# A change to a kernel

A Trainium2 kernel in raw Bass. Each change is traced through the code before it is run; then its result is given, and at the end why.

## The inputs

From the reference program:

~~~python
D_MODEL = 1024
BATCH = 1
SEQ = 1024
DEPTH = 1
DEC_BATCH = 8
DEC_SEQ = 4
PAST_LEN = 8192
PAGE_SIZE = 128
D_CONV = D_MODEL // 2
D_POOL = D_MODEL - D_CONV
D_MIX = D_CONV + D_POOL
CONV_WIDTH = 31
CONV_CTX = CONV_WIDTH - 1
CONV_HEADS = 8
POOL_WINDOWS = (2, 4, 8, 16)
N_POOL_GROUPS = len(POOL_WINDOWS)
POOL_GROUP = D_POOL // N_POOL_GROUPS
POOL_CTX = max(POOL_WINDOWS) - 1
N_MEM = 256
X_HEADS = 4
X_HEAD_DIM = D_MODEL // X_HEADS
D_FF = 4 * D_MODEL
LN_EPS = 1e-5
DN_ALPHA = (2.0 * DEPTH) ** 0.25
DN_BETA = (8.0 * DEPTH) ** -0.25
kernel_name = "hybrid_conv_pool_xattn_decoder_step"
_drawn_inputs = setup_inputs
def setup_inputs(seed: int = 0) -> dict:
    key = jax.random.key(seed)
    ks = iter(jax.random.split(key, 40))
    nrm = lambda shape, scale: jax.random.normal(next(ks), shape, jnp.float32) * scale
    d_in = 2 * D_CONV + D_POOL
    return {
        "x_prompt": nrm((BATCH, SEQ, D_MODEL), 1.0),
        "x_sample": nrm((DEC_BATCH, DEC_SEQ, D_MODEL), 1.0),
        "mem_prompt": nrm((BATCH, N_MEM, D_MODEL), 1.0),
        "cache_mem_k": nrm((DEPTH, DEC_BATCH, N_MEM, X_HEADS, X_HEAD_DIM), 1.0),
        "cache_mem_v": nrm((DEPTH, DEC_BATCH, N_MEM, X_HEADS, X_HEAD_DIM), DN_BETA),
        "state_conv": nrm((DEPTH, DEC_BATCH, CONV_CTX, D_CONV), 0.5),
        "state_pool": nrm((DEPTH, DEC_BATCH, POOL_CTX, D_POOL), 1.0),
        "w_in": nrm((DEPTH, D_MODEL, d_in), D_MODEL ** -0.5),
        "b_in": nrm((DEPTH, d_in), 0.02),
        "conv_w": nrm((DEPTH, CONV_WIDTH, D_CONV), CONV_WIDTH ** -0.5),
        "conv_b": nrm((DEPTH, D_CONV), 0.02),
        "gn_g": 1.0 + nrm((DEPTH, D_CONV), 0.02),
        "gn_b": nrm((DEPTH, D_CONV), 0.02),
        "pool_w": nrm((DEPTH, N_POOL_GROUPS, POOL_GROUP, POOL_GROUP), POOL_GROUP ** -0.5),
        "pool_scale": 1.0 + nrm((DEPTH, D_POOL), 0.1),
        "w_out": nrm((DEPTH, D_MIX, D_MODEL), D_MIX ** -0.5 * DN_BETA),
        "ln1_g": 1.0 + nrm((DEPTH, D_MODEL), 0.02),
        "ln1_b": nrm((DEPTH, D_MODEL), 0.02),
        "xq_w": nrm((DEPTH, D_MODEL, D_MODEL), D_MODEL ** -0.5),
        "xk_w": nrm((DEPTH, D_MODEL, D_MODEL), D_MODEL ** -0.5),
        "xv_w": nrm((DEPTH, D_MODEL, D_MODEL), D_MODEL ** -0.5 * DN_BETA),
        "xo_w": nrm((DEPTH, D_MODEL, D_MODEL), D_MODEL ** -0.5 * DN_BETA),
        "ln2_g": 1.0 + nrm((DEPTH, D_MODEL), 0.02),
        "ln2_b": nrm((DEPTH, D_MODEL), 0.02),
        "w1": nrm((DEPTH, D_MODEL, D_FF), D_MODEL ** -0.5),
        "b1": nrm((DEPTH, D_FF), 0.02),
        "w2": nrm((DEPTH, D_FF, D_MODEL), D_FF ** -0.5 * DN_BETA),
        "b2": nrm((DEPTH, D_MODEL), 0.02),
        "ln3_g": 1.0 + nrm((DEPTH, D_MODEL), 0.02),
        "ln3_b": nrm((DEPTH, D_MODEL), 0.02),
    }
def setup_inputs(seed=0):
    import zlib
    import numpy as np
    out = dict(_drawn_inputs(seed))
    spreads = {}
    factors = {'b_in': 2.689,
     'conv_b': 6.293,
     'gn_g': 21.4,
     'gn_b': 22.128,
     'ln1_g': 2.729,
     'ln1_b': 2.741,
     'ln2_g': 2.706,
     'ln2_b': 2.747,
     'b1': 4.62,
     'b2': 18.826,
     'ln3_g': 7.581,
     'ln3_b': 8.015,
     'pool_scale': 3.84}
    for name, (base, spread) in spreads.items():
        noise = np.random.default_rng([zlib.crc32(name.encode()), seed]).standard_normal(out[name].shape)
        drawn = base * np.exp(spread * noise) if base else spread * noise
        out[name] = __import__('jax').numpy.asarray(drawn.astype(out[name].dtype))
    for name, factor in factors.items():
        out[name] = (out[name] * factor).astype(out[name].dtype)
    return out
~~~

## The kernel

This version passes the check below. Parts that the changes do not touch are left out, as marked.

~~~python
from contextlib import ExitStack
import concourse.bass as bass
from concourse import mybir
P = 128
D = 1024
NB = D // P
TP = 1024
SB, ST = 8, 4
TS = SB * ST
T = TP + TS
D_CONV = 512
CB = D_CONV // P
# ... lines 13 to 16 left out
PCTX = 15
NMEM = 256
HEADS = 4
FF = 4096
FFG = 4
GB = FF // P // FFG
ALPHA = 2.0 ** 0.25
SCALE = 256.0 ** -0.5
EPS = 1e-5
CHUNKS = ((0, 384), (384, 768), (768, 1056))
# ... lines 27 to 30 left out
SLAB = NB * P
# ... lines 32 to 34 left out
DPEXT = ST + PCTX
BLK = 2 * T
S_IN, S_K, S_V, S_E1, S_E2, S_XQ, S_XO, S_FF = 0, 12, 20, 28, 32, 36, 44, 54
VALUE, GATE, POOLED = (0, 2, 6, 10), (1, 3, 7, 11), (9, 8, 5, 4)
POOL_BANKS = (2, 5, 0, 3)
MEM_SLABS = S_E1 - S_K
NSLAB = S_FF + FFG * 2 * GB
GROWS = 3 * 2 * CB
# ... lines 43 to 51 left out
CHUNK_OF = [0, 0, 0, 1, 1, 1, 2, 2]
SIX = {b: 1 for b in range(6)}
LN_MEAN = {6: 2, 7: 1}
def times(n, banks):
# ... lines 56 to 62 stand in the diff
def mapped(banks):
    return {ATT_BANKS[b]: n for b, n in banks.items()}
ONE_BANK = ({0: 4, 3: 4}, (0, 3))
HALVES = (times(4, SIX), (5,))
# ... lines 67 to 78 left out
for _g in range(FFG):
    STAGES += [(f"W1{_g}", *LINEAR), (f"W2{_g}", *LINEAR)]
STAGES += [("C3", LN_MEAN, ()), ("T3", SIX, ())]
FREED, FILLED = {}, {}
_n, _f = {b: 0 for b in range(8)}, {b: 0 for b in range(8)}
for _name, _uses, _silent in STAGES:
    FREED[_name], FILLED[_name] = dict(_n), dict(_f)
# ... lines 86 to 88 left out
def decoder_step(nc, xT, memT, slabs, pool_w, params, consts, conv_state, pool_state, dec_kv,
# ... lines 90 to 95 left out
    BASE = 16512
    O_XH = BASE
    O_XL = O_XH + NB * T * 4
    O_Q = O_XL + NB * T * 4
    O_W = O_Q + NB * BLK * 4
    O_KV = O_W + 6 * SLAB * 4
# ... lines 102 to 105 left out
    def at(name, shape, dt, offset):
        return nc.alloc_sbuf_tensor_at(name, shape, dt, offset=offset)
    xh = at("x_high", [P, NB, T], f32r, O_XH)
    xl = at("x_low", [P, NB, T], f32r, O_XL)
    xf = at("x_full", [P, NB, T], f32, O_XL)
# ... lines 111 to 114 left out
    raw = at("w_raw", [P, 2, SLAB], f32, O_W)
    raw_slots = [raw[:, b, :].rearrange("p (a n) -> p a n", a=2) for b in range(2)]
    wh = at("w_high", [P, 2, SLAB], f32r, O_W + 2 * SLAB * 4)
    wl = at("w_low", [P, 2, SLAB], f32r, O_W + 4 * SLAB * 4)
# ... lines 119 to 140 left out
    acc = at("ffn_sum", [P, NB, T], f32, O_KV)
    relu = at("relu", [P, 2, T], f32, O_KV + NB * T * 4)
    s3 = at("ln3_scratch", [P, 4, T], f32, O_XH)
    par = at("params", [P, NPAR], f32, O_PAR)
    con = at("consts", [P, NCONST], f32, O_CON)
    out_high = at("w_out_high", [P, 2, SLAB], f32r, O_Q + CB * BLK * 4)
    out_low = at("w_out_low", [P, 2, SLAB], f32r, O_Q + CB * BLK * 4 + 2 * SLAB * 4)
# ... lines 148 to 153 stand in the diff
    inv128, inv64, ident = con[:, 0:P], con[:, P:2 * P], con[:, 2 * P:3 * P]
    def col(name, i=0, n=1):
        c = COLS[name] + i
        return par[:, c:c + n] if isinstance(c, int) else par[:, bass.ds(c, n)]
    ps = [ctx.enter_context(nc.psum_tensor(f"bank{b}", [P, 512], f32)) for b in range(6)]
# ... lines 159 to 161 left out
    def sem(name):
        if name not in sems:
            sems[name] = ctx.enter_context(nc.semaphore(name))
        return sems[name]
    full = [sem(f"bank_full{b}") for b in range(8)]
    free = [sem(f"bank_free{b}") for b in range(8)]
    split_done, used = sem("split_done"), sem("slab_used")
    class Own:
        def __init__(self, eng, name):
            self.eng, self.sem, self.n = eng, sem(name), 0
        def done(self, ins):
            ins.then_inc(self.sem, 1)
            self.n += 1
            return self.n
        def wait(self, n=None):
            self.eng.wait_ge(self.sem, self.n if n is None else n)
        def link(self, ins):
            self.done(ins)
            self.wait()
# ... lines 181 to 189 left out
    def over_blocks(ap, n=NB):
        return ap.unsqueeze(1).broadcast_to([P, n, ap.shape[-1]])
    def slab_arrived(eng, stage, n, p, c, i, last=2):
        b = 3 * p + c
        if c == last:
            eng.wait_ge(used, n + 1)
        else:
            eng.wait_ge(full[b], FILLED[stage][b] + i + 1)
        return b
# ... lines 199 to 203 left out
    def _(sp):
# ... lines 205 to 243 left out
        def load_dec(n, used_before):
            if used_before:
                sp.wait_ge(sem("dec_used"), used_before)
            slot = DEC_SLOT[n]
            sp.dma_start(dkv[:, slot].rearrange("p j n -> p (j n)"), dec_kv[n]).then_inc(sem(f"dec_in{slot}"), 16)
        def load_next(n):
            sp.wait_ge(split_done, n - 1)
# ... lines 251 to 256 left out
        sp.wait_ge(full[VALUES[1]], FILLED["ATT"][VALUES[1]] + 8)
        load_dec(10, 0)
        for i in range(4):
            load_next(S_XO + 4 + i)
# ... lines 261 to 272 stand in the diff
            sp.wait_ge(sem(f"conv_out{i}"), 32)
        for g in range(PB):
            sp.wait_ge(sem(f"pool_out{g}"), 32)
    @block.gpsimd
    def _(pool):
        high_done = sem("high_done")
        own = Own(pool, "pool_own")
# ... lines 280 to 282 left out
        def split(n, p, turn, own=0, slots=(wh, wl), freed=None, at=None):
            high, low = slots
            slot = p if at is None else at
            pool.wait_ge(sem(f"raw_in{p}"), 16 * (turn + 1 - own // 4))
            if not (isinstance(n, int) and n < 2):
                pool.wait_ge(used, n - 1 if freed is None else freed)
                pool.sem_inc(sem("slot_turned"), 1)
            pool.tensor_tensor(high[:, slot, :], raw[:, p, :], one, ALU.mult).then_inc(high_done, 1)
            pool.wait_ge(high_done, n + 1 - (S_E1 - 2 if own else 0))
            pool.tensor_tensor(low[:, slot, :], raw[:, p, :], high[:, slot, :].bitcast(f32), ALU.subtract).then_inc(split_done, 1)
        def splits(lo, hi):
            with pool.Fori(lo // 2, hi // 2) as i:
                for p in range(2):
                    split(2 * i + p, p, i, MEM_SLABS if lo >= S_E1 else 0)
# ... lines 297 to 307 stand in the diff
            pool.tensor_tensor(s[:, 1, 0:a], s[:, 1, 0:a], s[:, 3, 0:a], ALU.add).then_inc(sem("ln_sq_used"), 1)
        def square_sum_last(k):
            a, z = CHUNKS[2]
            pool.wait_ge(sem("ln_sq_late"), k + 1)
# ... lines 312 to 314 left out
            pool.tensor_tensor(s[:, 1, a:z], s[:, 1, a:z], s[:, 3, o:o + z - a], ALU.add).then_inc(sem("ln_sq_late_used"), 1)
        def square_sum_6(n, c):
            scr = s3 if n == 3 else s
            a, z = CHUNKS[c]
            pool.wait_ge(sem("ln_sq6"), BY_CHUNK[n] + c + 1)
            pool.tensor_tensor(scr[:, 1, a:z], scr[:, 1, a:z], scr[:, 3, a:z], ALU.add).then_inc(sem("ln_sq6_used"), 1)
        def low(n):
# ... lines 322 to 462 left out
        def ln_low(n, c, lo=0, hi=NB):
# ... lines 464 to 474 left out
        split(36, 0, 18, MEM_SLABS, freed=S_E2 + 1)
        squares_added(2, 3, 5)
        ln_low(1, 0, 4)
        split(37, 1, 18, MEM_SLABS, freed=S_E2 + 2)
# ... lines 479 to 482 left out
        for c, (a, z) in enumerate(CHUNKS):
# ... lines 484 to 487 left out
            for b in range(2):
                ins = pool.tensor_tensor(xf[:, b, a:z], xh[:, b, a:z].bitcast(f32), xl[:, b, a:z].bitcast(f32), ALU.add)
# ... lines 490 to 494 left out
        pool.wait_ge(sem("dec_q_zero"), 1)
        pool.wait_ge(sem("q_low"), 3)
        for h in range(HEADS):
            part = [q[:, 2 * h:2 * h + 2, j, TP:T].bitcast(f32).rearrange("p f (n t) -> p f n t", n=SB) for j in range(2)]
# ... lines 499 to 509 stand in the diff
        for j in range(2, 6):
            split(S_XO + j, j % 2, (S_XO + j) // 2, MEM_SLABS, kept, S_XO, j % 4)
        square_sum_12(1)
        square_sum_12(2)
        split(S_XO + 6, 0, (S_XO + 6) // 2, MEM_SLABS, freed=S_XO + 1)
# ... lines 515 to 529 left out
        split(S_FF, 0, S_FF // 2, MEM_SLABS, kept, S_XO + 5, 2)
        square_sum_last(4)
        split(S_FF + 1, 1, S_FF // 2, MEM_SLABS, kept, S_XO + 6, 3)
        square_sum_last(5)
        square_sum_last(6)
        ln_low(2, 1)
# ... lines 536 to 545 stand in the diff
            if not (isinstance(n, int) and n == 0):
                pe.wait_ge(free[b], n)
        def product(out, w_high, w_low, x_high, x_low, first, last):
            pe.matmul(out, w_high, x_high, start=first, stop=False)
            pe.matmul(out, w_high, x_low, start=False, stop=False)
            return pe.matmul(out, w_low, x_high, start=False, stop=last)
        def slab_chunk(stage, p, c, i, parts, a, z, ready, signal, slots=(wh, wl)):
            b = 3 * p + c
            take(b, FREED[stage][b] + i)
            for k in range(NB):
# ... lines 556 to 558 left out
                high, low = parts(k, a, z)
                last = product(ps[b][:, 0:z - a], slots[0][:, p, w], slots[1][:, p, w], high, low, k == 0, k == NB - 1)
            last.then_inc(signal, 1)
        def slab(stage, n, p, i, parts, chunks=CHUNKS, ready=None):
            pe.wait_ge(split_done, n + 1)
            for c, (a, z) in enumerate(chunks):
                slab_chunk(stage, p, c, i, parts, a, z, ready, used if c == len(chunks) - 1 else full[3 * p + c])
        def pair_by_chunks(stage, n0, ready, i=0, parts=None, slots=(wh, wl), after=None):
            for c, (a, z) in enumerate(CHUNKS):
                for p in range(2):
                    if c == 0:
                        pe.wait_ge(split_done, n0 + p + 1)
                    slab_chunk(stage, p, c, i, parts or x_parts, a, z, ready if p == 0 else None,
# ... lines 572 to 579 stand in the diff
            return xh[:, k, a:z], xl[:, k, a:z]
        def q_parts(k, a, z):
            return q[:, k, 0, a:z], q[:, k, 1, a:z]
        def pairs(stage, n0, lo, hi, parts, chunks=CHUNKS, ready=None):
            with pe.Fori(lo, hi) as i:
                for p in range(2):
                    slab(stage, n0 + 2 * i + p, p, i, parts, chunks, ready)
        def first_pair(stage, n0, parts, chunks=CHUNKS, ready=None):
            for p in range(2):
                slab(stage, n0 + p, p, 0, parts, chunks, ready if p == 0 else None)
# ... lines 590 to 596 left out
        with pe.Fori(0, 4) as i:
            for p in range(2):
                pe.wait_ge(sem("split_half"), 2 * i + p + 1)
                take(3 * p, FREED["K"][3 * p] + i)
                for k in range(NB):
# ... lines 602 to 604 left out
                    last = product(ps[3 * p][:, 0:NMEM], wh[:, p, w], wl[:, p, w], mem[:, 0, k], mem[:, 1, k], k == 0, k == 7)
                last.then_inc(used, 1)
        def pool_map(g):
# ... lines 608 to 610 left out
            for c, (a, z) in enumerate(CHUNKS):
# ... lines 612 to 616 left out
                last = pe.matmul(ps[b][:, 0:zp - a], w, qf[:, CB + g, PCTX + a:PCTX + zp], start=True, stop=True)
# ... lines 618 to 641 left out
        def half_chunk(stage, p, turn, k0, m, c, ready=None, slots=(wh, wl), pivoted=False):
# ... lines 643 to 655 left out
        def half_slab(stage, n, p, turn, k0, blocks=(0, 1), ready=None):
# ... lines 657 to 666 left out
        def gn_variances(i):
# ... lines 668 to 670 left out
            for c, (a, z) in enumerate(CHUNKS):
                row = 2 * (CB * c + i)
                w = col("half", GROWS - 2 - row, GROWS)
                last = pe.matmul(ps[6][0:GROWS, 0:z - a], w, qf[:, i, T + a:T + z], start=(i == 0 and c == 0),
# ... lines 675 to 692 left out
        half_slab("E1C", S_E1 + 3, 1, 0, CB, blocks=(0,))
        pe.wait_ge(sem("gn_select"), 1)
        pe.wait_ge(sem("gn_rstd"), 1)
# ... lines 696 to 710 stand in the diff
            if late:
                pe.wait_ge(sem("ln_d_late"), NB)
            elif n == 1:
                pe.wait_ge(sem("ln1_summed"), 6 * (c + 1))
                pe.wait_ge(sem("ln1_joined"), NB * (c + 1))
            else:
                pe.wait_ge(sem("ln_d7"), BY_CHUNK[n] + c + 1)
            take(c, FREED[f"T{n}"][c])
            pe.matmul(ps[c][:, 0:z - a], inv64, src[:, 0, a:z], start=True, stop=False)
            pe.matmul(ps[c][:, 0:z - a], inv64, xf[:, SECOND[-1] if n == 2 and c == 2 else NB - 1, a:z], start=False, stop=True).then_inc(full[c], 1)
# ... lines 721 to 901 left out
        pe.wait_ge(sem("ln_y"), 1)
# ... lines 903 to 935 left out
        for g in range(FFG):
            n0 = S_FF + g * 2 * GB
            if g == 0:
                pair_by_chunks("W10", n0, x_normed(2), slots=(keep_high[:, 2:4], keep_low[:, 2:4]), after=last_stats(2))
            else:
                first_pair(f"W1{g}", n0, x_parts)
            pairs(f"W1{g}", n0, 1, 4, x_parts)
            def hidden_ready(c, k, g=g):
                if k == 0:
# ... lines 945 to 958 stand in the diff
        for i, (f, a, z) in enumerate(PIECES):
            act.wait_ge(sem(f"x_in{i}"), 16)
            act.copy(xh[:, f, a:z], xf[:, f, a:z]).then_inc(sem("x_high"), 1)
        act.wait_ge(sem("mem_in"), 16)
        act.copy(mem[:, 0], memf[:, 1]).then_inc(sem("mem_high"), 1)
        act.wait_ge(sem("const_in"), 32)
        def in_high(n):
            p = n % 2
            act.wait_ge(sem(f"raw_in{p}"), 16 * (n // 2 + 1))
            act.wait_ge(used, n - 1)
# ... lines 969 to 985 left out
        def pool_inputs(g):
            n = POOLED[g]
            p, turn = n % 2, n // 2
            for c, (a, z) in enumerate(CHUNKS):
                b = slab_arrived(act, "IN", n, p, c, turn)
                zp = min(z, TP)
                ins = act.activation(qf[:, CB + g, PCTX + a:PCTX + zp], ps[b][:, 0:zp - a], ACT.Identity,
                                     bias=col("b_in", 2 * CB + g))
# ... lines 994 to 1115 left out
        def out_high_half(n):
            slot, high = n % 2, wh if n < S_E2 + 2 else out_high
# ... lines 1118 to 1122 left out
        def ln_1():
# ... lines 1124 to 1129 left out
            def square(c, lo, hi):
                a, z = CHUNKS[c]
                for j in range(lo, hi):
                    act.wait_ge(sem("ln1_joined"), NB * c + j + 1)
                    act.activation(squares[:, j, a:z] if j else s[:, 1, a:z], xf[:, j, a:z], ACT.Square)\
                        .then_inc(sem("ln1_squared"), 1)
            mean_square, std, affine = ln_parts(1, s)
# ... lines 1137 to 1140 left out
            for c in (1, 2):
# ... lines 1142 to 1147 left out
                if c == 1:
                    square(c, 5, 7)
                affine(c - 1, 1)
                if c == 1:
                    square(c, 7, NB)
            mean_square(2)
# ... lines 1154 to 1172 stand in the diff
                act.activation(scr[:, 0, a:z], ps[c][:, 0:z - a], ACT.Square).then_inc(sem("ln_mean_sq"), 1)
            def std(c):
                a, z = CHUNKS[c]
                act.wait_ge(sem("ln_var"), 3 * (n - 1) + c + 1)
                y = ps[3 + c][:, 0:z - a]
                act.activation(y, y, ACT.Sqrt, bias=col("eps")).then_inc(sem("ln_std"), 1)
            def affine(c, half):
                a, z = CHUNKS[c]
                for j in range(4 * half, 4 * half + 5):
# ... lines 1182 to 1188 stand in the diff
                        act.copy(xh[:, j - 1, a:z], xf[:, j - 1, a:z]).then_inc(sem("x_norm_high"), 1)
            return mean_square, std, affine
        def ln_chunks(n, scr):
            mean_square, std, affine = ln_parts(n, scr)
            def square(j, c):
                a, z = CHUNKS[c]
                act.wait_ge(sem(f"ln_d{j}"), BY_CHUNK[n] + c + 1)
                if j == 7:
                    act.wait_ge(sem("ln_sq6_used"), BY_CHUNK[n] + c + 1)
                act.activation(scr[:, 3, a:z], xf[:, j, a:z], ACT.Square).then_inc(sem(f"ln_sq{j}"), 1)
            def late_square(k):
                a, z = CHUNKS[2]
                act.wait_ge(sem("ln_d_late"), k + 1)
                if k >= 3:
                    act.wait_ge(sem("ln_sq_late_used"), k - 2)
                o = 0 if k % 2 == 0 else a
                out = scr[:, 3, o:o + z - a] if k else scr[:, 1, a:z]
                act.activation(out, xf[:, SECOND[k], a:z], ACT.Square).then_inc(sem("ln_sq_late"), 1)
            square(6, 0)
            square(7, 0)
            square(6, 1)
# ... lines 1210 to 1250 stand in the diff
        with act.Fori(0, 3) as i:
            for p in range(2):
                for c, (a, z) in enumerate(CHUNKS):
                    b = slab_arrived(act, "XQ", S_XQ + 2 * i + p, p, c, i)
                    act.activation(q[:, bass.ds(2 * i + p, 1), 0, a:z], ps[b][:, 0:z - a].unsqueeze(1), ACT.Copy,
                                   scale=SCALE).then_inc(sem("q_high"), 1)
        def last_q_high(c, p):
            a, z = CHUNKS[c]
            b = slab_arrived(act, "XQ", S_XQ + 6 + p, p, c, 3)
            act.activation(q[:, 6 + p, 0, a:z], ps[b][:, 0:z - a], ACT.Copy, scale=SCALE).then_inc(sem("q_high"), 1)
# ... lines 1261 to 1312 left out
        def pivot_kept(stage, c, b):
            a, z = CHUNKS[c]
            act.wait_ge(full[b], FILLED[stage][b] + 1)
            act.copy(s[:, 2, a:z], ps[b][:, 0:z - a]).then_inc(free[b], 1)
        def square_12(j):
            act.wait_ge(sem("ln_d"), j + 1)
            if j >= 2:
                act.wait_ge(sem("ln_sq_used"), j - 1)
            z = CHUNKS[1][1]
            act.activation(s[:, 3 if j else 1, 0:z], xf[:, j, 0:z], ACT.Square).then_inc(sem("ln_sq"), 1)
# ... lines 1323 to 1337 left out
        act.wait_ge(sem("ln_sq_used"), NB - 3)
        ln_chunks(2, s)
        for g in range(FFG):
            stage, n0 = f"W1{g}", S_FF + g * 2 * GB
            for i in range(GB // 2):
                for p in range(2):
                    j = 2 * i + p
                    for c, (a, z) in enumerate(CHUNKS):
                        done = 24 * g + 3 * j + c
                        b = slab_arrived(act, stage, n0 + j, p, c, i)
                        if done >= 6:
                            act.wait_ge(sem("square"), done - 5)
                        act.activation(relu[:, p, a:z], ps[b][:, 0:z - a], ACT.Relu, bias=col("b1", GB * g + j))\
# ... lines 1351 to 1357 stand in the diff
        stt, tt, ts = dve.scalar_tensor_tensor, dve.tensor_tensor, dve.tensor_scalar
        for i, (f, a, z) in enumerate(PIECES):
            dve.wait_ge(sem("x_high"), i + 1)
            tt(xl[:, f, a:z], xf[:, f, a:z], xh[:, f, a:z].bitcast(f32), ALU.subtract).then_inc(sem("x_low"), 1)
        dve.wait_ge(sem("mem_high"), 1)
        tt(mem[:, 1], memf[:, 1], mem[:, 0].bitcast(f32), ALU.subtract).then_inc(sem("mem_low"), 1)
# ... lines 1364 to 1383 left out
        def conv(i, lo=0, hi=TAPS):
# ... lines 1385 to 1437 left out
        for i in range(CB):
            for c, (a, z) in enumerate(CHUNKS):
                turn, b = divmod(3 * i + c, 5)
                b = GT_BANKS[b]
                dve.wait_ge(full[b], FILLED["GT"][b] + turn + 1)
                tt(qf[:, i, a:z], qf[:, i, a:z], ps[b][:, 0:z - a], ALU.mult).then_inc(free[b], 1)
            for u in range(3 * i, 3 * i + 3):
                turn, b = divmod(u, 5)
                b = GT_BANKS[b]
                dve.wait_ge(free[b], FREED["GT"][b] + turn + 1)
            dve.sem_inc(sem("gn_n"), 1)
        for i in range(CB):
# ... lines 1450 to 1467 stand in the diff
                dve.wait_ge(full[3 + c], FILLED[f"T{n}"][3 + c] + 1)
                dve.wait_ge(sem("ln_mean_sq"), i0 + c + 1)
                if n == 2 and c == 2:
# ... lines 1471 to 1476 stand in the diff
                tt(y, y, scr[:, 0, a:z], ALU.subtract).then_inc(sem("ln_var"), 1)
# ... lines 1478 to 1484 stand in the diff
                else:
                    ins.then_inc(free[c], 1)
                    dve.wait_ge(free[c], FREED[f"T{n}"][c] + 1)
            def invert(c):
                a, z = CHUNKS[c]
                dve.wait_ge(sem("ln_std"), i0 + c + 1)
                own.link(dve.reciprocal(ps[3 + c][:, 0:z - a], ps[3 + c][:, 0:z - a]))
# ... lines 1492 to 1504 stand in the diff
                tt(xf[:, j, a:z], xf[:, j, a:z], scr[:, 2, a:z], ALU.subtract).then_inc(sem(f"ln_d{j}"), 1)
                if j == 6:
                    dve.wait_ge(sem("ln_d6"), BY_CHUNK[n] + c + 1)
                    own.link(tt(scr[:, 0, a:z], scr[:, 0, a:z], xf[:, j, a:z], ALU.add))
            variance, centre, invert, scale = norm_parts(n, scr)
            shifted(6, 0)
            shifted(7, 0)
            shifted(6, 1)
            variance(0)
            centre(0, 0)
            invert(0)
            scale(0, 0)
# ... lines 1517 to 1582 stand in the diff
                a, z = CHUNKS[c]
                b, turn = 3 * (j % 2) + c, j // 2
                if b == 5:
                    dve.wait_ge(used, S_E2 + turn + 1)
                else:
                    dve.wait_ge(full[b], FILLED["E2"][b] + turn + 1)
                tt(xf[:, j, a:z], xf[:, j, a:z], ps[b][:, 0:z - a], ALU.add).then_inc(free[b], 1)
# ... lines 1590 to 1596 left out
            def add(j, c):
                a, z = CHUNKS[c]
                y = ps[6 + c % 2][:, 0:z - a]
                dve.wait_ge(sem("ln1_joined"), NB * c + j + 1)
                if j > 1:
                    dve.wait_ge(sem("ln1_summed"), 6 * c + j - 1)
                tt(y if j < 6 else s[:, 0, a:z], y if j > 1 else xf[:, 0, a:z], xf[:, j, a:z], ALU.add)\
                    .then_inc(sem("ln1_summed"), 1)
                if j == 6:
                    dve.wait_ge(sem("ln1_summed"), 6 * (c + 1))
                    dve.sem_inc(free[6 + c % 2], 1)
            def blocks(c, lo, hi):
# ... lines 1609 to 1758 left out
            tt(xf[:, j, 0:z], xf[:, j, 0:z], s[:, 2, 0:z], ALU.subtract).then_inc(sem("ln_d"), 1)
            dve.wait_ge(sem("ln_d"), j + 1)
# ... lines 1761 to 1764 left out
        def join_late(k):
            a, z = CHUNKS[2]
            j, b = SECOND[k], 6 + k % 2
            dve.wait_ge(used, S_XO + 3 + k)
            stt(xf[:, j, a:z], xf[:, j, a:z], ALPHA, ps[b][:, 0:z - a], ALU.mult, ALU.add).then_inc(free[b], 1)
            dve.wait_ge(free[b], FREED["XO2"][b] + k // 2 + 1)
            if k == 0:
                dve.sem_inc(sem("ln_y_late"), 1)
        def shift_late(k):
            a, z = CHUNKS[2]
            j = SECOND[k]
            if k == 0:
                dve.wait_ge(free[2], FREED["C2L"][2] + 1)
            tt(xf[:, j, a:z], xf[:, j, a:z], s[:, 2, a:z], ALU.subtract).then_inc(sem("ln_d_late"), 1)
            if k < NB - 1:
                dve.wait_ge(sem("ln_d_late"), k + 1)
                if k == 0:
                    own.link(dve.tensor_copy(s[:, 0, a:z], xf[:, j, a:z]))
                else:
                    own.link(tt(s[:, 0, a:z], s[:, 0, a:z], xf[:, j, a:z], ALU.add))
# ... lines 1785 to 1790 left out
                dve.sem_inc(sem("ln_y"), 1)
# ... lines 1792 to 1805 left out
        for g in range(FFG):
            n0 = S_FF + g * 2 * GB
            for j in range(GB):
                p = j % 2
                for c, (a, z) in enumerate(CHUNKS):
                    done = 24 * g + 3 * j + c
                    dve.wait_ge(free[3 * p + c], FREED[f"W1{g}"][3 * p + c] + j // 2 + 1)
                    full_part = qf[:, j, T + a:T + z]
                    tt(full_part, relu[:, p, a:z], relu[:, p, a:z], ALU.mult).then_inc(sem("square"), 1)
                    dve.wait_ge(sem("hidden_high"), done + 1)
                    tt(q[:, j, 1, a:z], full_part, q[:, j, 0, a:z].bitcast(f32), ALU.subtract).then_inc(sem("hidden_low"), 1)
# ... lines 1817 to 1819 left out
            if g < FFG - 1:
                for j in range(NB):
                    p, i = j % 2, j // 2
                    for c, (a, z) in enumerate(CHUNKS):
                        b = slab_arrived(dve, f"W2{g}", n0 + GB + j, p, c, i)
# ... lines 1825 to 1833 stand in the diff
           ln1_g, ln1_b, xq_w, xk_w, xv_w, xo_w, ln2_g, ln2_b, w1, b1, w2, b2, ln3_g, ln3_b):
    import numpy as np
    import concourse.bacc as bacc
# ... lines 1837 to 1841 left out
    def blocks(w, k=NB):
# ... lines 1843 to 1898 left out
~~~

## The check

Each version is built for the chip and then run in the instruction-level simulator with its race detector on. The run must end, and the outputs must be finite and agree with the reference within bounds. A version can fail by a data race, a semaphore race, a deadlock, NaN or inf, wrong values, a read of memory that it has not written, or a refusal by the build. The simulator fills memory that was never written with NaN and refuses most reads of bytes that still belong to an earlier tile.

## Change 1, to the kernel above

~~~diff
--- before.py
+++ after.py
@@ -56,7 +56,9 @@
     return {b: n * k for b, k in banks.items()}
 LINEAR = (times(4, SIX), (2, 5))
 SCORE, TURNED, VALUES, DSCORE, DTURNED, DPICK = (6, 7, 0), (1, 4), (2, 5), 3, 5, 2
-BY_CHUNK = {2: 0, 3: 2}
+BY_CHUNK = {2: 0}
+LAST = NSLAB - NB
+BY_ACT, BY_DVE, BY_POOL = (0, 1, 2, 6, 7), (3, 4, 5), (6, 7)
 SECOND = (0, 1, 2, 3, 6, 7, 4, 5)
 SAMPLE_AT = (4, 6, 4, 0)
 DEC_SLOT = [1 + n % 2 for n in range(8)] + [(n + 1) % 3 for n in range(8)]
@@ -148,6 +150,8 @@
     squares = at("squares", [P, NB, T], f32, O_XH)
     first_round = at("first_round", [P, T], f32r, O_S + 2 * T * 4)
     minus128 = at("minus_128", [P, P], f32r, O_PAR)
+    late_high = at("w_late_high", [P, 6, SLAB], f32r, O_XH + 4 * T * 4)
+    late_low = at("w_late_low", [P, 6, SLAB], f32r, O_XH + 4 * T * 4 + 6 * SLAB * 4)
     small = at("small", [P, 80], f32, O_SMALL)
     ones = at("ones", [P, 1], f32, O_SMALL + 320)
     poolw = qf[:, CB - 1, BLK - PB * P:BLK]
@@ -261,12 +265,20 @@
             load_dec(11 + i, 9 + i)
         load_dec(15, 13)
         loads(S_XO + 8, NSLAB)
-        for c, (a, z) in enumerate(CHUNKS):
+        for c, (a, z) in enumerate(CHUNKS[:2]):
             for h in range(2):
                 sp.wait_ge(sem("x_norm"), NB * (6 + c) + 4 * (h + 1))
                 f = slice(4 * h, 4 * h + 4)
-                sp.dma_start(yT[:, f, a:z], xf[:, f, a:z]).then_inc(sem("y_out"), 16)
-        sp.wait_ge(sem("y_out"), 96)
+                sp.dma_start(yT[:, f, a:z], acc[:, f, a:z]).then_inc(sem("y_out"), 16)
+        a, z = CHUNKS[2]
+        for k in range(4):
+            f = slice(2 * k, 2 * k + 2)
+            by_act, by_dve = (sum(j < 2 * k + 2 for j in done) for done in (BY_ACT, BY_DVE))
+            sp.wait_ge(sem("y_by_act"), by_act)
+            if by_dve:
+                sp.wait_ge(sem("y_by_dve"), by_dve)
+            sp.dma_start(yT[:, f, a:z], acc[:, f, a:z]).then_inc(sem("y_out"), 16)
+        sp.wait_ge(sem("y_out"), 128)
         sp.wait_ge(sem("k_out"), 16)
         sp.wait_ge(sem("v_out"), 16)
         for i in range(CB):
@@ -297,11 +309,6 @@
         def restore(b):
             pool.tensor_tensor(xf[:, b, :], xh[:, b, :].bitcast(f32), xl[:, b, :].bitcast(f32), ALU.add)\
                 .then_inc(sem("x_restored"), 1)
-        def square_sum(n, *blocks):
-            scr = s3 if n == 3 else s
-            for j in blocks:
-                pool.wait_ge(sem("ln_sq"), (NB - 2) * (n - 2) + j + 1)
-                pool.tensor_tensor(scr[:, 1, :], scr[:, 1, :], scr[:, 3, :], ALU.add).then_inc(sem("ln_sq_used"), 1)
         def square_sum_12(j):
             a = CHUNKS[2][0]
             pool.wait_ge(sem("ln_sq"), j + 1)
@@ -499,11 +506,6 @@
             pool.tensor_tensor(qz[:, 2 * h:2 * h + 2, :, h * ST:(h + 1) * ST], part[0], part[1], ALU.add)\
                 .then_inc(sem("dec_q"), 1)
         splits(44, 46)
-        def splits_and_sums(n, n0):
-            for j in range(2, 6):
-                split(n0 + 2 + j, j % 2, (n0 + 2 + j) // 2, MEM_SLABS)
-                square_sum(n, *((1, 2) if j == 2 else (j,)))
-            square_sum_6(n, 0)
         kept = (keep_high, keep_low)
         for b in VALUES:
             pool.wait_ge(full[b], FILLED["ATT"][b] + 8)
@@ -536,10 +538,25 @@
         split(S_FF + 2, 0, S_FF // 2 + 1, MEM_SLABS, freed=S_XO + 7)
         ln_low(2, 2)
         split(S_FF + 3, 1, S_FF // 2 + 1, MEM_SLABS, freed=S_XO + 8)
-        splits(S_FF + 4, NSLAB - 4)
-        splits_and_sums(3, NSLAB - NB)
-        square_sum_6(3, 1)
-        square_sum_6(3, 2)
+        splits(S_FF + 4, LAST + 2)
+        for j in range(2, NB):
+            pool.wait_ge(sem("late_w_high"), j - 1)
+            pool.tensor_tensor(late_low[:, j - 2, :], raw[:, j % 2, :], late_high[:, j - 2, :].bitcast(f32), ALU.subtract)\
+                .then_inc(split_done, 1)
+        for c, (a, z) in enumerate(CHUNKS):
+            for j in range(1, NB - 1):
+                pool.wait_ge(sem("ln3_squared"), NB * c + j + 1)
+                if j > 1:
+                    pool.wait_ge(sem("ln3_added"), 6 * c + j - 1)
+                pool.tensor_tensor(s3[:, 1, a:z], s3[:, 1, a:z], s3[:, 2 + j % 2, a:z], ALU.add).then_inc(sem("ln3_added"), 1)
+        a, z = CHUNKS[2]
+        pool.wait_ge(sem("tail_mean"), 1)
+        for j in BY_POOL:
+            pool.tensor_tensor(acc[:, j, a:z], acc[:, j, a:z], s3[:, 2, a:z], ALU.subtract).then_inc(sem("tail_centred"), 1)
+        pool.wait_ge(sem("tail_rstd"), 1)
+        for i, j in enumerate(BY_POOL):
+            pool.wait_ge(sem("tail_centred"), i + 1)
+            pool.tensor_tensor(acc[:, j, a:z], acc[:, j, a:z], s3[:, 0, a:z], ALU.mult).then_inc(sem("tail_scaled"), 1)
     @block.tensor
     def _(pe):
         def take(b, n):
@@ -572,8 +589,6 @@
                                used if c == 2 else full[3 * p + c], slots)
                     if after and p == 0:
                         after(c)
-        def earlier_stats(n):
-            return lambda c: ln_stats(n, c - 1) if c else None
         def last_stats(n):
             return lambda c: None if c else ln_stats(n, 2)
         def x_parts(k, a, z):
@@ -696,15 +711,9 @@
         for i in range(CB):
             gn_spread(i)
         half_slab("E1D", S_E1 + 3, 1, 0, CB, blocks=(1,))
-        def ln_pivot(n):
-            pe.wait_ge(sem("ln_y"), n - 1)
-            for c, (a, z) in enumerate(CHUNKS):
-                b = 6 + c % 2
-                take(b, FREED[f"C{n}"][b] + c // 2)
-                pe.matmul(ps[b][:, 0:z - a], inv128, xf[:, 0, a:z], start=True, stop=True).then_inc(full[b], 1)
         def ln_stats(n, c):
             a, z = CHUNKS[c]
-            src = s3 if n == 3 else s
+            src = s
             last_square = squares[:, NB - 1, a:z] if n == 1 else src[:, 3, a:z]
             pe.wait_ge(sem("inv_d_set"), 1)
             late = n == 2 and c == 2
@@ -945,14 +954,51 @@
                     pe.wait_ge(sem("hidden_low"), 24 * g + 21)
                 if k == NB - 1:
                     pe.wait_ge(sem("hidden_low"), 24 * g + 21 + c + 1)
-            first_pair(f"W2{g}", n0 + GB, q_parts, ready=hidden_ready)
             if g < FFG - 1:
+                first_pair(f"W2{g}", n0 + GB, q_parts, ready=hidden_ready)
                 pairs(f"W2{g}", n0 + GB, 1, 4, q_parts)
-            else:
-                ln_pivot(3)
-                pairs(f"W2{g}", n0 + GB, 1, 3, q_parts)
-                pair_by_chunks(f"W2{g}", n0 + GB + 6, None, 3, q_parts, after=earlier_stats(3))
-                ln_stats(3, 2)
+        def down_chunk(j, c):
+            a, z = CHUNKS[c]
+            b = 3 * (j % 2) + c
+            high, low, slot = (wh, wl, j) if j < 2 else (late_high, late_low, j - 2)
+            if c == 0:
+                pe.wait_ge(split_done, LAST + j + 1)
+            take(b, FREED[f"W2{FFG - 1}"][b] + j // 2)
+            for k in range(NB):
+                if j == 0:
+                    hidden_ready(c, k)
+                w = slice(k * P, (k + 1) * P)
+                last = product(ps[b][:, 0:z - a], high[:, slot, w], low[:, slot, w], *q_parts(k, a, z), k == 0, k == NB - 1)
+            last.then_inc(used if c == 2 else full[b], 1)
+        def pivot_3(c):
+            a, z = CHUNKS[c]
+            b = 6 + c % 2
+            pe.wait_ge(sem("ln3_first"), c + 1)
+            if c:
+                pe.wait_ge(sem("ln3_summed"), 6 * c)
+            take(b, FREED["C3"][b] + c // 2)
+            pe.matmul(ps[b][:, 0:z - a], inv128, acc[:, 0, a:z], start=True, stop=True).then_inc(full[b], 1)
+        def stats_3(c):
+            a, z = CHUNKS[c]
+            mean, var = ps[c][:, 0:z - a], ps[3 + c][:, 0:z - a]
+            take(c, FREED["T3"][c])
+            take(3 + c, FREED["T3"][3 + c])
+            pe.wait_ge(sem("ln3_summed"), 6 * (c + 1))
+            pe.matmul(mean, inv64, s3[:, 0, a:z], start=True, stop=False)
+            pe.wait_ge(sem("ln3_added"), 6 * (c + 1))
+            pe.matmul(var, inv64, s3[:, 1, a:z], start=True, stop=False)
+            pe.wait_ge(sem("ln3_shifted"), NB * (c + 1))
+            pe.matmul(mean, inv64, acc[:, NB - 1, a:z], start=False, stop=True).then_inc(full[c], 1)
+            pe.wait_ge(sem("ln3_squared"), NB * (c + 1))
+            pe.matmul(var, inv64, s3[:, 3, a:z], start=False, stop=True).then_inc(full[3 + c], 1)
+        for c in range(3):
+            for j in range(NB):
+                down_chunk(j, c)
+                if j == 1:
+                    pivot_3(c)
+                    if c:
+                        stats_3(c - 1)
+        stats_3(2)
     @block.scalar
     def _(act):
         own = Own(act, "act_own")
@@ -1154,19 +1200,7 @@
             std(2)
             affine(2, 0)
             affine(2, 1)
-        def ln(n, scr):
-            for c, (a, z) in enumerate(CHUNKS):
-                b = 6 + c % 2
-                act.wait_ge(full[b], FILLED[f"C{n}"][b] + c // 2 + 1)
-                act.copy(scr[:, 2, a:z], ps[b][:, 0:z - a]).then_inc(free[b], 1)
-            for j in range(NB - 2):
-                act.wait_ge(sem("ln_d"), (NB - 2) * (n - 2) + j + 1)
-                if j >= 2:
-                    act.wait_ge(sem("ln_sq_used"), (NB - 3) * (n - 2) + j - 1)
-                act.activation(scr[:, 3 if j else 1, :], xf[:, j, :], ACT.Square).then_inc(sem("ln_sq"), 1)
-            act.wait_ge(sem("ln_sq_used"), (NB - 3) * (n - 1))
-            ln_chunks(n, scr)
-        def ln_parts(n, scr):
+        def ln_parts(n, scr, x=xf):
             def mean_square(c):
                 a, z = CHUNKS[c]
                 act.wait_ge(full[c], FILLED[f"T{n}"][c] + 1)
@@ -1182,7 +1216,7 @@
                     if j < 4 * half + 4:
                         if j % 2 == 0:
                             act.wait_ge(sem("ln_scaled"), 4 * c + 12 * (n - 1) + j // 2 + 1)
-                        act.activation(xf[:, j, a:z], xf[:, j, a:z], ACT.Identity, scale=col(f"ln{n}_g", j),
+                        act.activation(x[:, j, a:z], x[:, j, a:z], ACT.Identity, scale=col(f"ln{n}_g", j),
                                        bias=col(f"ln{n}_b", j)).then_inc(sem("x_norm"), 1)
                     if j > 4 * half and n < 3:
                         act.wait_ge(sem("x_norm"), NB * (3 * (n - 1) + c) + j)
@@ -1210,41 +1244,24 @@
             mean_square(0)
             std(0)
             square(7, 1)
-            if n == 2:
-                mean_square(1)
-                std(1)
-                pivot_kept("C2L", 2, 2)
-                act.wait_ge(used, S_XO + 4)
-                affine(0, 0)
-                affine(0, 1)
-                late_square(0)
-                late_square(1)
-                late_square(2)
-                affine(1, 0)
-                late_square(3)
-                late_square(4)
-                late_square(5)
-                affine(1, 1)
-                late_square(6)
-                late_square(7)
-                mean_square(2)
-                std(2)
-                affine(2, 0)
-                affine(2, 1)
-                return
-            affine(0, 0)
-            square(6, 2)
             mean_square(1)
             std(1)
-            if n == 3:
-                square(7, 2)
+            pivot_kept("C2L", 2, 2)
+            act.wait_ge(used, S_XO + 4)
+            affine(0, 0)
             affine(0, 1)
-            if n < 3:
-                square(7, 2)
+            late_square(0)
+            late_square(1)
+            late_square(2)
             affine(1, 0)
+            late_square(3)
+            late_square(4)
+            late_square(5)
+            affine(1, 1)
+            late_square(6)
+            late_square(7)
             mean_square(2)
             std(2)
-            affine(1, 1)
             affine(2, 0)
             affine(2, 1)
         ln_1()
@@ -1351,7 +1368,52 @@
                             .then_inc(free[b], 1)
                         act.wait_ge(sem("square"), done + 1)
                         act.copy(q[:, j, 0, a:z], qf[:, j, T + a:T + z]).then_inc(sem("hidden_high"), 1)
-        ln(3, s3)
+        def late_w_high(j):
+            n = LAST + j
+            act.wait_ge(sem(f"raw_in{j % 2}"), 16 * (n // 2 + 1 - MEM_SLABS // 4))
+            act.wait_ge(used, LAST)
+            act.copy(late_high[:, j - 2, :], raw[:, j % 2, :]).then_inc(sem("late_w_high"), 1)
+        def square_3(c, lo, hi):
+            a, z = CHUNKS[c]
+            for j in range(lo, hi):
+                act.wait_ge(sem("ln3_shifted"), NB * c + j + 1)
+                if j >= 3:
+                    act.wait_ge(sem("ln3_added"), 6 * c + j - 2)
+                act.activation(s3[:, 2 + j % 2 if j else 1, a:z], acc[:, j, a:z], ACT.Square).then_inc(sem("ln3_squared"), 1)
+        mean_square, std, affine = ln_parts(3, s3, acc)
+        late_w_high(2)
+        late_w_high(3)
+        late_w_high(4)
+        for j in range(3):
+            square_3(0, j, j + 1)
+            late_w_high(5 + j)
+        square_3(0, 3, NB)
+        for c in (1, 2):
+            square_3(c, 0, 3)
+            mean_square(c - 1)
+            std(c - 1)
+            square_3(c, 3, 6)
+            affine(c - 1, 0)
+            square_3(c, 6, NB - 1)
+            if c == 1:
+                square_3(c, 7, NB)
+            affine(c - 1, 1)
+        square_3(2, 7, NB)
+        a, z = CHUNKS[2]
+        mean_square(2)
+        act.wait_ge(sem("ln3_added"), 18)
+        act.copy(s3[:, 2, a:z], ps[2][:, 0:z - a]).then_inc(sem("tail_mean"), 1)
+        std(2)
+        act.wait_ge(sem("tail_inverted"), 1)
+        act.wait_ge(sem("ln_var"), 9)
+        act.copy(s3[:, 0, a:z], ps[5][:, 0:z - a]).then_inc(sem("tail_rstd"), 1)
+        for j in BY_ACT:
+            if j in BY_POOL:
+                act.wait_ge(sem("tail_scaled"), BY_POOL.index(j) + 1)
+            else:
+                act.wait_ge(sem("ln_scaled"), 32 + j // 2 + 1)
+            act.activation(acc[:, j, a:z], acc[:, j, a:z], ACT.Identity, scale=col("ln3_g", j), bias=col("ln3_b", j))\
+                .then_inc(sem("y_by_act"), 1)
     @block.vector
     def _(dve):
         own = Own(dve, "dve_own")
@@ -1450,18 +1512,7 @@
             dve.wait_ge(sem("mix_high"), 3 * PB + i + 1)
             tt(q[:, i, 1, :], qf[:, i, T:2 * T], q[:, i, 0, :].bitcast(f32), ALU.subtract).then_inc(sem("mix_low"), 1)
         e1_join(7)
-        def ln_block(n, scr, j):
-            k = (NB - 2) * (n - 2) + j + 1
-            if j == 0:
-                for b, uses in LN_MEAN.items():
-                    dve.wait_ge(free[b], FREED[f"C{n}"][b] + uses)
-            tt(xf[:, j, :], xf[:, j, :], scr[:, 2, :], ALU.subtract).then_inc(sem("ln_d"), 1)
-            dve.wait_ge(sem("ln_d"), k)
-            if j == 0:
-                own.link(dve.tensor_copy(scr[:, 0, :], xf[:, j, :]))
-            else:
-                own.link(tt(scr[:, 0, :], scr[:, 0, :], xf[:, j, :], ALU.add))
-        def norm_parts(n, scr):
+        def norm_parts(n, scr, x=xf):
             i0 = 3 * (n - 1)
             def variance(c):
                 a, z = CHUNKS[c]
@@ -1471,6 +1522,8 @@
                     dve.wait_ge(sem("ln_d_late"), NB)
                 elif n == 1:
                     dve.wait_ge(sem("ln1_joined"), NB * (c + 1))
+                elif n == 3:
+                    dve.wait_ge(sem("ln3_shifted"), NB * (c + 1))
                 else:
                     dve.wait_ge(sem("ln_d7"), BY_CHUNK[n] + c + 1)
                 y = ps[3 + c][:, 0:z - a]
@@ -1478,7 +1531,7 @@
             def centre(c, h):
                 a, z = CHUNKS[c]
                 dve.wait_ge(full[c], FILLED[f"T{n}"][c] + 1)
-                x4 = xf[:, 4 * h:4 * h + 4, a:z]
+                x4 = x[:, 4 * h:4 * h + 4, a:z]
                 ins = tt(x4, x4, over_blocks(ps[c][:, 0:z - a], 4), ALU.subtract)
                 if h == 0:
                     own.done(ins)
@@ -1492,13 +1545,13 @@
             def scale(c, h):
                 a, z = CHUNKS[c]
                 for j in (4 * h, 4 * h + 2):
-                    x2 = xf[:, j:j + 2, a:z]
+                    x2 = x[:, j:j + 2, a:z]
                     tt(x2, x2, over_blocks(ps[3 + c][:, 0:z - a], 2), ALU.mult).then_inc(sem("ln_scaled"), 1)
                 if h == 1:
                     dve.wait_ge(sem("ln_scaled"), 12 * (n - 1) + 4 * (c + 1))
                     dve.sem_inc(free[3 + c], 1)
             return variance, centre, invert, scale
-        def ln_last(n, scr, join, late=None):
+        def ln_last(n, scr, join, late):
             def shifted(j, c):
                 a, z = CHUNKS[c]
                 join(j, c, a, z)
@@ -1517,66 +1570,28 @@
             shifted(7, 1)
             centre(0, 1)
             scale(0, 1)
-            if late:
-                join_late, shift_late = late
-                join_late(0)
-                variance(1)
-                centre(1, 0)
-                join_late(1)
-                invert(1)
-                shift_late(0)
-                shift_late(1)
-                scale(1, 0)
-                join_late(2)
-                shift_late(2)
-                centre(1, 1)
-                scale(1, 1)
-                for k in range(3, NB):
-                    join_late(k)
-                    shift_late(k)
-                variance(2)
-                centre(2, 0)
-                centre(2, 1)
-                invert(2)
-                scale(2, 0)
-                scale(2, 1)
-                return
-            shifted(6, 2)
+            join_late, shift_late = late
+            join_late(0)
             variance(1)
             centre(1, 0)
-            shifted(7, 2)
+            join_late(1)
             invert(1)
+            shift_late(0)
+            shift_late(1)
+            scale(1, 0)
+            join_late(2)
+            shift_late(2)
             centre(1, 1)
-            scale(1, 0)
             scale(1, 1)
+            for k in range(3, NB):
+                join_late(k)
+                shift_late(k)
             variance(2)
             centre(2, 0)
             centre(2, 1)
             invert(2)
             scale(2, 0)
             scale(2, 1)
-        def joins(arrived, freed, n, scr, add):
-            def join(j, c, a, z):
-                b = arrived(j, c)
-                add(j, c, a, z, ps[b][:, 0:z - a]).then_inc(free[b], 1)
-                return b
-            for j in range(NB - 2):
-                for c, (a, z) in enumerate(CHUNKS):
-                    join(j, c, a, z)
-                for c in range(3):
-                    b = 3 * (j % 2) + c
-                    dve.wait_ge(free[b], freed[b] + j // 2 + 1)
-                if j == 0:
-                    dve.sem_inc(sem("ln_y"), 1)
-                if j == 2:
-                    ln_block(n, scr, 0)
-                    ln_block(n, scr, 1)
-                if j >= 2:
-                    ln_block(n, scr, j)
-            def join_last(j, c, a, z):
-                b = join(j, c, a, z)
-                dve.wait_ge(free[b], freed[b] + j // 2 + 1)
-            ln_last(n, scr, join_last)
         def ln_1():
             variance, centre, invert, scale = norm_parts(1, s)
             def join(j, c):
@@ -1825,9 +1840,58 @@
                         tt(acc[:, j, a:z], acc[:, j, a:z], ps[b][:, 0:z - a], ALU.add).then_inc(free[b], 1)
                 for b in range(6):
                     dve.wait_ge(free[b], FREED[f"W2{g}"][b] + 4)
+        variance, centre, invert, scale = norm_parts(3, s3, acc)
+        def block_3(c, j):
+            a, z = CHUNKS[c]
+            pivot, total = ps[6 + c % 2][:, 0:z - a], ps[7 - c % 2][:, 0:z - a]
+            b = slab_arrived(dve, f"W2{FFG - 1}", LAST + j, j % 2, c, j // 2)
+            tt(acc[:, j, a:z], acc[:, j, a:z], ps[b][:, 0:z - a], ALU.add).then_inc(free[b], 1)
+            dve.wait_ge(free[b], FREED[f"W2{FFG - 1}"][b] + j // 2 + 1)
+            if j == 0:
+                dve.sem_inc(sem("ln3_first"), 1)
+                return
+            if j == 1:
+                dve.wait_ge(full[6 + c % 2], FILLED["C3"][6 + c % 2] + c // 2 + 1)
+            for i in ((0, 1) if j == 1 else (j,)):
+                tt(acc[:, i, a:z], acc[:, i, a:z], pivot, ALU.subtract).then_inc(sem("ln3_shifted"), 1)
+            dve.wait_ge(sem("ln3_shifted"), NB * c + j + 1)
+            if j < 7:
+                if j > 1:
+                    dve.wait_ge(sem("ln3_summed"), 6 * c + j - 1)
+                tt(total if j < 6 else s3[:, 0, a:z], total if j > 1 else acc[:, 0, a:z], acc[:, j, a:z], ALU.add)\
+                    .then_inc(sem("ln3_summed"), 1)
             else:
-                joins(lambda j, c: slab_arrived(dve, f"W2{g}", n0 + GB + j, j % 2, c, j // 2), FREED[f"W2{g}"], 3, s3,
-                      lambda j, c, a, z, y: tt(xf[:, j, a:z], acc[:, j, a:z], y, ALU.add))
+                dve.sem_inc(free[6 + c % 2], 1)
+        def blocks_3(c, lo, hi):
+            for j in range(lo, hi):
+                block_3(c, j)
+        blocks_3(0, 0, NB)
+        for c in (1, 2):
+            blocks_3(c, 0, 3)
+            variance(c - 1)
+            centre(c - 1, 0)
+            blocks_3(c, 3, 4)
+            invert(c - 1)
+            blocks_3(c, 4, 5)
+            scale(c - 1, 0)
+            blocks_3(c, 5, 6)
+            centre(c - 1, 1)
+            blocks_3(c, 6, 7)
+            scale(c - 1, 1)
+            blocks_3(c, 7, NB)
+        a, z = CHUNKS[2]
+        n = NB - len(BY_POOL)
+        variance(2)
+        dve.wait_ge(full[2], FILLED["T3"][2] + 1)
+        own.done(tt(acc[:, 0:n, a:z], acc[:, 0:n, a:z], over_blocks(ps[2][:, 0:z - a], n), ALU.subtract))
+        invert(2)
+        dve.sem_inc(sem("tail_inverted"), 1)
+        for j in range(0, n, 2):
+            x2 = acc[:, j:j + 2, a:z]
+            tt(x2, x2, over_blocks(ps[5][:, 0:z - a], 2), ALU.mult).then_inc(sem("ln_scaled"), 1)
+        for j in BY_DVE:
+            dve.wait_ge(sem("ln_scaled"), 32 + j // 2 + 1)
+            ts(acc[:, j, a:z], acc[:, j, a:z], col("ln3_g", j), col("ln3_b", j), ALU.mult, ALU.add).then_inc(sem("y_by_dve"), 1)
     ctx.close()
 def kernel(x_prompt, x_sample, mem_prompt, cache_mem_k, cache_mem_v, state_conv, state_pool,
            w_in, b_in, conv_w, conv_b, gn_g, gn_b, pool_w, pool_scale, w_out,
~~~

### Trace

1. Hunks in order.
- Constants: `BY_CHUNK` loses key 3; `LAST = NSLAB - NB` = 118-8 = 110; owner tuples are added.
- Aliases `late_high`/`late_low` over the `xh`/`xl` bytes.
- SP: output comes from `acc`; chunk 2 goes out in four DMAs.
- Pool: `square_sum` and `splits_and_sums` go; late lows, square sums and a tail on blocks 6, 7 arrive.
- PE: `ln_pivot` and `earlier_stats` go; `down_chunk`, `pivot_3`, `stats_3` run chunk-outer.
- ACT: `ln` goes; `late_w_high`, `square_3` and a tail arrive.
- DVE: `ln_block` and `joins` go; `block_3` and a tail arrive; `norm_parts` takes `x`.

2. Do the late slabs fit over dead bytes? `xh` takes 8·1056·4 = 33792 bytes, `s3` the first 16896. `late_high` spans 16896 to 41472 and `late_low` 41472 to 66048, both from O_XH; `xl` ends at 67584. There is no overlap with `s3` or `O_Q`. The last PE readers of `xh`/`xl` are W13 slabs 102 to 109. `act.wait_ge(used, LAST)` holds ACT until all 110 slabs are used, and Pool's low follows `late_w_high`. The initialisation of `acc` is left out, but it precedes the W2 accumulations that read `acc`.

3. Raw slots. For n = 112, `16 * (n // 2 + 1 - MEM_SLABS // 4)` with MEM_SLABS = 16 gives turn 56+1-4, matching `split`. `splits(S_FF + 4, LAST + 2)` covers slabs 58 to 111. The load of slab 114 waits for `split_done` 113, raised by Pool's subtraction for 112 after ACT's copy. So neither reader can lose raw bytes to the next load. Pool's wait of `j - 1` is 1 for j=2 and 6 for j=7, equal to ACT's copies.

4. Can ACT and PE block each other over late slabs? ACT does 2, 3, 4, then square 0, late 5, square 1, late 6, square 2, late 7. Squares 0 and 1 need DVE's `block_3(0, 1)`, which needs PE slabs 0, 1 and the pivot; square 2 needs slab 2. All those splits are issued earlier, and squares 0 to 2 wait on no Pool addition. The cycle does not form.

5. Banks under chunk-outer order. Chunk 0 uses only banks 0 and 3 (turns 0 to 3), chunk 1 banks 1 and 4, chunk 2 banks 2 and 5. `stats_3(c)` uses c and 3+c after four W23 frees each, while PE moves on to other banks. `take(c, FREED["T3"][c])` enforces it.

6. Banks 6 and 7. Pivots go to 6, 7, 6 and totals to 7, 6, 7. Could pivot 1 overwrite total 0? `pe.wait_ge(sem("ln3_summed"), 6 * c)` requires all six sums, j=6's read included. Pivot 2 on bank 6 needs `free[6]`, raised at j=7 of chunk 0, and 12 sums. Total 1 overwrites pivot 0 only after DVE waited for all eight shifts.

7. Squares. Slot `2 + j % 2` at j=3 waits for `6c+1` additions, freeing j=1; j=7 waits for `6c+5`, freeing j=5. Chunks use disjoint columns. Pool at j=1 waits for two squares, so `s3[:, 1]` exists; at j=2 it waits for its own first addition. PE's last variance matmul reads slot 3 after eight squares, holding j=7.

8. Interleaved normalization. PE at c=1 does slabs 0, 1, pivot 1, `stats_3(0)`, then slab 2. ACT finished chunk 0's squares before asking for chunk 1's. DVE takes blocks 0 to 2, then `variance(0)` waits for `ln_mean_sq` 6+0+1 = 7, which ACT raises after square 2. `std(0)` waits for `ln_var` 7. `scale(0, 0)` gives `ln_scaled` 26 before ACT's affine waits of 25 and 26. For c=2 the same order holds, and `scale(1, 1)` precedes block 7, so `affine(1, 1)` before the last square cannot stall.

9. Does `centre` overwrite `acc` while ACT still squares it? `full[c]` alone would not show that, but `variance` waits for `full[3 + c]`, raised after `ln3_squared` reaches 8(c+1). `own.link` in `invert` waits for the earlier centring; the second half waits on `free[c]` before scaling. Those chains close.

10. Tail. DVE centres blocks 0 to 5 and Pool 6, 7. `tail_mean` follows `full[2]`, itself after 24 shifts and 18 sums, and ACT's last square precedes it on a strict FIFO queue. The copy into `s3[:, 2]` waits for 18 additions. The copy into `s3[:, 0]` could destroy DVE's variance operand; `act.wait_ge(sem("ln_var"), 9)` closes that. `ln_scaled` ends at 35: ACT waits for 33, 33, 34 and DVE for 34, 35, 35. GpSimd touches only SBUF copies, never PSUM.

11. Shared PSUM reads remain. After `tail_inverted`, ACT runs `act.copy(s3[:, 0, a:z], ps[5]...)` while DVE multiplies by `ps[5]`; nothing orders the two. ACT's copy of `ps[2]` and DVE's centring are likewise unordered. Both sides only read, so no stale value follows from ordinary access ordering. The Trainium skill warns that ScalarE and VectorE reading one bank and quadrant together still raise a collision on silicon. Whether the simulator's detector counts two reads is not shown. This stays open as the main risk.

12. Output. First two chunks: `x_norm` stands at 48 = NB·6 beforehand; waits 52, 56, 60, 64 match the affines. Chunk 2 waits on (ACT, DVE) counts (2,0), (3,1), (3,3), (5,3), covering each pair. Eight DMAs give 128.

13. Removed names. `ln_stats` is now only called for earlier norms. `n == 3` takes its own branch in `variance`, so `BY_CHUNK[3]` is not read. Printed calls to removed helpers are all gone; lines 721 to 901 are left out. The `inv_d_set` wait was met by PE in earlier norms.

14. Weighing: every write-read chain has a closing line, arithmetic matches the old norm with `acc` in place of `xf`, and no cycle appears. The riskiest access is the unordered pair of reads of `ps[5]`; if the detector counts reads, a bank conflict comes first. For data, the riskiest write is ACT's reuse of `s3[:, 0]`, closed by the `ln_var` 9 wait. The forecast is a pass, with a bank conflict as the alternative.

Verdict before the run: it passes the check (chance of passing: 70 in 100).

### Result

The version failed with a data race.

~~~text
PsumBankConflict: PSUM bank conflict (core 0): DVE READ(bank2) and the earlier Activation READ(bank2) both use PSUM bank 2, partitions 0-31, and nothing orders them: the earlier instruction is Activation instruction #666 and engine DVE is only synchronized with Activation instructions through #665.
Prior Instruction I-8804 : ACT TensorCopy wait:S[ln3_added]>=18 out=[dt.float32@ln3_scratch_81_set+2880:[[4224, 128], [1, 288]]] in=[dt.float32@bank2_set:[[512, 128], [1, 288]]]  update:S[tail_mean]++1
Current Instruction I-10913 : DVE TensorTensor wait:S[bank_full2]>=24 out=[dt.float32@ffn_sum_79_set+768:[[8448, 128], [1056, 6], [1, 288]]] in=[dt.float32@ffn_sum_79_set+768:[[8448, 128], [1056, 6], [1, 288]], dt.float32@bank2_set:[[512, 128], [0, 6], [1, 288]]] op=AluOpType.subtract  update:S[dve_own]++1
~~~

## Trying a fix

Step 11 found this fault. Activation #666 copies `ps[2]`, raises `tail_mean`; DVE's centring waits only on `bank_full2` 24, while `ln_mean_sq` covers #665. DVE must wait for `tail_mean`. The `ps[5]` copy and multiplications repeat the slip and need `tail_rstd`.

~~~diff
--- before.py
+++ after.py
@@ -1884,7 +1884,9 @@
         variance(2)
         dve.wait_ge(full[2], FILLED["T3"][2] + 1)
+        dve.wait_ge(sem("tail_mean"), 1)
         own.done(tt(acc[:, 0:n, a:z], acc[:, 0:n, a:z], over_blocks(ps[2][:, 0:z - a], n), ALU.subtract))
         invert(2)
         dve.sem_inc(sem("tail_inverted"), 1)
+        dve.wait_ge(sem("tail_rstd"), 1)
         for j in range(0, n, 2):
             x2 = acc[:, j:j + 2, a:z]
~~~

Both copies signal on completion, so each DVE read now follows ACT's read of that bank. No cycle forms: `tail_mean` needs Pool's 18 additions and `full[2]`, and `tail_rstd` needs `tail_inverted`, which DVE raises before its new wait. Both semaphores reach 1 exactly once, and a second waiter changes no count. The remaining risk is a later fault in the tail or output that the first error hid; a pass is likelier. Chance of passing: 84 in 100.

The patched version passed the check.

The pass confirms that both waits leave the checker no conflict and that no deadlock results; the run was in the simulator, not on a chip. The patch cures the fault by ordering real accesses. It gives up the overlap of ACT's two copies with DVE's centring and multiplications. The kept `full[2]` wait adds no order: ACT met it in `mean_square(2)`, and DVE's `variance(2)` already waits for the `ln_mean_sq` that follows. The `tail_rstd` wait was not tested alone.

## Why change 1 failed

The deciding rule is that two reads of one PSUM bank and 32-partition quadrant by different engines conflict when nothing orders them. The message shows that the checker counts them, and the Trainium skill's PSUM page states the rule.

In the earlier kernel's third norm ACT had no second read of its mean and variance banks: the `ln_mean_sq` and `ln_std` waits followed ACT's last accesses.

A chip can be harmed too: that page reports collision errors and mostly wrong data when a ScalarE and a VectorE read of one bank and quadrant overlap.

The trace in hindsight. Step 11 found the very pair and called it unordered. It then leaned on "Both sides only read, so no stale value follows from ordinary access ordering": the collision rule makes no exception for reads, and the next sentence of that step cited it. The printed check names a data race as a failure without saying whether two reads count, so the detector's view was open; a 70 in 100 chance of passing over a hazard already named was a guess towards passing. Step 14 carried it into the forecast and ranked `ps[5]` as the risk, though the `ps[2]` pair is met first. The `ps[5]` pair was also unordered, likely the next report, and the patched version orders it. "Every write-read chain has a closing line" was the wrong test, since this fault needs no write. The recounted values of the other steps, such as 110, 66048, 35 and 128, hold.

To carry over. When a change gives a second engine a PSUM read, list both engines' accesses of that bank in the same 32-partition quadrant and find a completion wait, direct or through a chain, between each pair, reads against reads included. A shared wait on the producer's `full` semaphore orders neither reader against the other.
